# A change to a kernel

A Trainium2 kernel in Tile. Each change is traced through the code before it is run; then its result is given, and at the end why.

## The inputs

From the reference program:

~~~python
D_MODEL = 2048
BATCH = 1
SEQ = 256
DEPTH = 1
MEM_LEN = 256
RMS_EPS = 1e-6
MLSTM_HEADS = 4
MLSTM_WIDTH = D_MODEL // 2
MLSTM_V_DIM = MLSTM_WIDTH // MLSTM_HEADS
MLSTM_QK_DIM = MLSTM_V_DIM // 2
MLSTM_QK_WIDTH = MLSTM_HEADS * MLSTM_QK_DIM
MLSTM_CHUNK = 64
GATE_SOFTCAP = 15.0
RWKV_WIDTH = D_MODEL // 2
RWKV_HEAD = 64
RWKV_HEADS = RWKV_WIDTH // RWKV_HEAD
RWKV_DECAY_RANK = 64
RWKV_A_RANK = 64
RWKV_GATE_RANK = 160
RWKV_GN_EPS = 64e-5
MLSTM_COLS = (MLSTM_QK_WIDTH, MLSTM_QK_WIDTH, MLSTM_WIDTH, MLSTM_WIDTH, MLSTM_HEADS, MLSTM_HEADS)
RWKV_COLS = (RWKV_WIDTH, RWKV_WIDTH, RWKV_WIDTH, RWKV_DECAY_RANK, RWKV_A_RANK, RWKV_GATE_RANK)
MLSTM_TOTAL = sum(MLSTM_COLS)
RWKV_TOTAL = sum(RWKV_COLS)
GATE_TOTAL = 2 * D_MODEL
IN_COLS = MLSTM_TOTAL + RWKV_TOTAL + GATE_TOTAL
XATTN_HEADS = 4
XATTN_HEAD_DIM = 128
XATTN_WIDTH = XATTN_HEADS * XATTN_HEAD_DIM
D_FF = 4 * D_MODEL
CONV_WIDTH = 3
kernel_name = "hybrid_mlstm_rwkv7_gated_xattn_convffn"
~~~

The reference program's inputs, by name, type and shape:

~~~text
x: float32 [1, 256, 2048]
mem: float32 [1, 256, 2048]
mix_pre_norm: float32 [1, 2048]
w_in: float32 [1, 2048, 10536]
mlstm_b_i: float32 [1, 4]
mlstm_b_f: float32 [1, 4]
mlstm_head_norm: float32 [1, 1024]
rwkv_mu: float32 [1, 3360]
rwkv_w0: float32 [1, 1024]
rwkv_w_up: float32 [1, 64, 1024]
rwkv_a0: float32 [1, 1024]
rwkv_a_up: float32 [1, 64, 1024]
rwkv_g_up: float32 [1, 160, 1024]
rwkv_k_k: float32 [1, 1024]
rwkv_k_a: float32 [1, 1024]
rwkv_r_k: float32 [1, 16, 64]
rwkv_ln_g: float32 [1, 1024]
rwkv_ln_b: float32 [1, 1024]
w_branch_a: float32 [1, 1024, 2048]
w_branch_b: float32 [1, 1024, 2048]
w_mix_out: float32 [1, 2048, 2048]
mix_post_norm: float32 [1, 2048]
xattn_pre_norm: float32 [1, 2048]
mem_norm: float32 [1, 2048]
xattn_wq: float32 [1, 2048, 512]
xattn_wkv: float32 [1, 2048, 1024]
xattn_wo: float32 [1, 512, 2048]
xattn_post_norm: float32 [1, 2048]
ffn_pre_norm: float32 [1, 2048]
ffn_w_up: float32 [1, 2048, 16384]
ffn_conv_w: float32 [1, 3, 16384]
ffn_conv_b: float32 [1, 16384]
ffn_w_down: float32 [1, 8192, 2048]
ffn_post_norm: float32 [1, 2048]
~~~

## The kernel

This version passes the check below. Parts that the changes do not touch are left out, as marked.

~~~python
import math
from contextlib import ExitStack
import numpy as np
import concourse.bass as bass
import concourse.tile as tile
from concourse import mybir
F32 = mybir.dt.float32
F32R = mybir.dt.float32r
AF = mybir.ActivationFunctionType
ALU = mybir.AluOpType
AX = mybir.AxisListType
P = 128
D = 2048
S = 256
KD = D // P
EPS = 1e-6
GN_EPS = 64e-5
CAP = 15.0
DECAY = -math.exp(-0.5)
DFF = 8192
_COLS = [
    ("mixg", 16), ("xg", 16), ("mg", 16), ("fg", 16), ("hn", 8), ("mu", 27),
# ... lines 23 to 25 left out
PC = {}
# ... lines 27 to 30 left out
NPAR = _o
_CC = [("id", 128), ("sm", 64), ("im", 64), ("bd", 64)]
CC = {}
# ... lines 34 to 37 left out
NCON = _o
class Meter:
    def __init__(self, eng, fixed, per):
        self.eng, self.fixed, self.per, self.spent = eng, fixed, per, 0.0
    def __getattr__(self, name):
        f = getattr(self.eng, name)
        if name == "dma_start":
            return f
        def call(out, *a, **k):
            n = 1
            for w in out.shape[1:]:
                n *= w
            self.spent += self.fixed + self.per * n
            return f(out, *a, **k)
        return call
class Spread:
    RATE_D, RATE_A, CAP, DEBT = 790.0, 820.0, 1200.0, -700.0
    def __init__(self, act, dve):
        self.act, self.dve = act, dve
        self.bulk, self.back, self.chains = [], [], []
        self.cd = self.ca = 0.0
        self.tick = 0
    def _piece(self, s):
        d0, a0 = self.dve.spent, self.act.spent
        try:
            next(s["gen"])
        except StopIteration:
            s["done"] = True
        self.cd -= self.dve.spent - d0
        self.ca -= self.act.spent - a0
        if s["done"]:
            for l in (self.bulk, self.back, self.chains):
                if s in l:
                    l.remove(s)
    def add(self, gen, chain=0, phase=0, back=False, ahead_of=None):
        s = {"gen": gen, "done": False, "gap": chain, "next": self.tick + phase}
        if ahead_of in self.back:
            self.back.insert(self.back.index(ahead_of), s)
        else:
            (self.chains if chain else self.back if back else self.bulk).append(s)
        return s
    def own(self, gen):
        return {"gen": gen, "done": False}
    def half(self, front=False):
        self.tick += 1
        self.front = front
        self.cd = min(max(self.cd, self.DEBT) + self.RATE_D, self.CAP)
        self.ca = min(max(self.ca, self.DEBT) + self.RATE_A, self.CAP)
        for s in self.bulk[:1] + self.back[:2]:
            if self.cd > 0 and self.ca > 0 and not s["done"]:
                had = self.cd, self.ca
                self._piece(s)
                if (self.cd, self.ca) != had:
                    break
        for s in list(self.chains):
            if self.tick >= s["next"] and self.cd > -700 and self.ca > -700:
                self._piece(s)
                s["next"] = self.tick + s["gap"]
    def until(self, s, ready):
        while not ready():
            self._piece(s)
    def patience(self, s, n):
        for _ in range(n):
            if s["done"]:
                break
            yield
        self.need(s)
    def need(self, s):
        while s and not s["done"]:
            if s in self.bulk:
                self._piece(self.bulk[0])
            elif s in self.back:
                self._piece(self.back[0])
            else:
                self._piece(s)
def layer(tc, d, dbg=None):
    with ExitStack() as ctx:
        ctx.enter_context(tc.manual_schedule())
        _layer(ctx, tc, tc.nc, d, dbg or (lambda n, t: None))
def _layer(ctx, tc, nc, d, dbg):
    act, dve = Meter(nc.scalar, 200.0, 0.83), Meter(nc.vector, 130.0, 1.04)
    pool, pe, sp = nc.gpsimd, nc.tensor, nc.sync
    side = Spread(act, dve)
    cp = ctx.enter_context(tc.tile_pool(name="cp", bufs=1))
    wp = ctx.enter_context(tc.tile_pool(name="wp", bufs=4))
    mp = ctx.enter_context(tc.tile_pool(name="mp", bufs=1))
    pp = ctx.enter_context(tc.tile_pool(name="pp", bufs=4, space=bass.MemoryType.PSUM))
    def U(name, shape=None, dt=F32):
        return mp.tile(shape or [P, 8, S], dt, tag="U", bufs=7, name=name)
    def T2(name, shape=None, dt=F32):
        return mp.tile(shape or [P, 2, S], dt, tag="T2", bufs=6, name=name)
    def big(name, shape=None, dt=F32):
        return mp.tile(shape or [P, KD, S], dt, tag="big", bufs=2, name=name)
    def hT(name):
        return mp.tile([P, 2, KD, S], F32R, tag="hT", bufs=1, name=name)
    def C(name, tag, shape=None, dt=F32):
        return mp.tile(shape or [P, S], dt, tag=tag, bufs=1, name=name)
    def small(name, shape, bufs=2):
        return mp.tile(shape, F32, tag="sm_" + name, bufs=bufs, name=name)
    def acc(name, shape=None):
        return pp.tile(shape or [P, 512], F32, tag="acc", bufs=4, name=name)
    def aux(name, shape=None):
        return pp.tile(shape or [P, 512], F32, tag="aux", bufs=4, name=name)
    def mm(out, lhsT, rhs, start=True, stop=True):
        pe.matmul(out, lhsT, rhs, start=start, stop=stop, skip_group_check=True)
    def keep_warm(n):
        q = aux("warm", [P, P])
        for _ in range(n):
            mm(q, ones.broadcast_to((P, P)), ones.broadcast_to((P, P)))
    x0 = [U("x0"), U("x1")]
    xq = [x0[c // 4][:, c % 4 * 2:c % 4 * 2 + 2] for c in range(8)]
    par = cp.tile([P, NPAR], F32, name="par")
    act.dma_start(par[:, 0:16], d["par"][:, 0:16])
    act.dma_start(par[:, 16:NPAR], d["par"][:, 16:NPAR])
    con = cp.tile([P, NCON], F32, name="con")
    up = C("up", "bg0", [P, 1024])
    def pcol(n, i=0, w=1):
        return par[:, PC[n] + i:PC[n] + i + w]
    def ccol(n, w, o=0):
        return con[:, CC[n] + o:CC[n] + o + w]
    ident = ccol("id", 128)
    E2 = [slice(0, 64), slice(64, 128)]
    mhalf = cp.tile([P, 16], F32, name="mhalf")
    pool.memset(mhalf, -0.5)
    act.activation(mhalf[:, 0:1], mhalf[:, 0:1], AF.Copy)
    epsc = mhalf[:, 15:16]
    pool.memset(epsc, EPS)
    ones = cp.tile([P, 1], F32, name="ones")
    pool.memset(ones, 1.0)
    bones = cp.tile([P, P], F32R, name="bones")
    bf = C("bf", "ysb0", [P, P])
    pool.memset(bf, 0.0)
    for e in range(2):
        pool.memset(bf[E2[e], e * 64:e * 64 + 64], 1.0)
    pool.tensor_copy(bones, bf)
    seg = C("seg", "m1")
    pool.memset(seg, 1.0)
    pool.memset(seg[:, 0:S:64], 0.0)
    om = cp.tile([P, 27], F32, name="om")
    oka = cp.tile([P, 8], F32, name="oka")
    def rstd_of(out, ss, n, eps=EPS):
        v = small("var", [P, 8])[:, 0:out.shape[1]]
        dve.tensor_scalar(v, ss, 1.0 / n, eps, op0=ALU.mult, op1=ALU.add)
        pool.tensor_tensor(out, v, mhalf[:, 0:out.shape[1]], op=ALU.pow)
    def tables(name):
        nc.scalar.preload_act_table_set(name)
        act.spent += 1280.0
    def split(hi, lo, src):
        act.copy(hi, src)
        dve.tensor_sub(lo, src, hi)
    def split_gain(hi, lo, src, g):
        act.activation(hi, src, AF.Identity, scale=g)
        dve.scalar_tensor_tensor(lo, src, g, hi, op0=ALU.mult, op1=ALU.subtract)
    def halves(ap):
        return ap.rearrange("p k (b a) -> p k a b" if len(ap.shape) == 3 else "p (b a) -> p a b", a=2)
    def apart(ap):
        return ap.rearrange("p k (a b) -> p k a b" if len(ap.shape) == 3 else "p (a b) -> p a b", a=2)
    def turns(ap):
        return ap.rearrange("p (a b) -> p b a", a=2)
    def xsplit(hi, lo, src):
        split(apart(hi), apart(lo), halves(src))
    def xsplit_gain(hi, lo, src, g):
        split_gain(apart(hi), apart(lo), halves(src), g)
    def times(out, ps, row):
        if len(ps.shape) == 3:
            row = bc(row, ps.shape[1])
        dve.tensor_mul(apart(out), halves(ps), apart(row))
    def bc(ap, n):
        return ap.unsqueeze(1).broadcast_to((ap.shape[0], n, ap.shape[1]))
    class Stat:
        def __init__(self, name, tag="ysb1", sq="au"):
            self.name, self.tag, self.sq = name, tag, sq
            self.rc = cp.tile([P, 2], F32, name=name + "_c")
            self.n = 0
            self.done = False
        def start(self):
            self.acc = C(self.name, self.tag, [P, 2, S])
        def square(self):
            return C("sq", f"{self.sq}{self.n % 2}", [P, 2, S])
        def add(self, src):
            if self.n == 0:
                self.start()
                act.activation(self.acc, src, AF.Square)
            else:
                q = self.square()
                act.activation(q, src, AF.Square)
                dve.tensor_add(self.acc, self.acc, q)
            self.n += 1
        def fold(self):
            dve.tensor_add(self.acc[:, 0], self.acc[:, 0], self.acc[:, 1])
            self.parts = [self.acc[:, 0]]
        def last(self, src, tag, meanwhile):
            q, sq = aux("st", [P, S]), C("sql", tag, [P, 2, S])
            every = ones.broadcast_to((P, P))
            mm(q, every, self.parts[0], stop=False)
            for j in range(2):
                act.activation(sq[:, j], src[:, j], AF.Square)
                mm(q, every, sq[:, j], start=False, stop=j == 1)
            meanwhile()
            self.root(q)
            self.done = True
        def root(self, q):
            self.rb = cp.tile([P, S], F32, tag="strb", bufs=1, name=self.name + "_b")
            act.activation(self.rb, q, AF.Ln, scale=1.0 / D, bias=epsc)
            act.activation(self.rb, self.rb, AF.Exp, scale=-0.5)
        def column(self):
            q = aux("st", [P, 2])
            for i, v in enumerate(self.parts):
                for t in range(2):
                    mm(q[:, t:t + 1], v[:, t * P:(t + 1) * P], ones, start=(i == 0 and t == 0),
                       stop=(i == len(self.parts) - 1))
            rstd_of(self.rc, q, D)
            self.done = True
        def rows(self, n, m):
            self.fold()
            for _ in range(n):
                yield
            while not side.front:
                yield
            q = aux("st", [P, S])
            mm(q, ones.broadcast_to((P, P)), self.parts[0])
            self.root(q)
            for _ in range(m):
                yield
            self.done = True
        def row(self):
            q = aux("stb", [P, S])
            for t in range(2):
                mm(q[:, t * P:(t + 1) * P], self.rc[:, t:t + 1].broadcast_to((P, P)), ident)
            return q
        def column_of_sums(self, n=1, m=1, front=False):
            self.fold()
            for _ in range(n):
                yield
            while front and not side.front:
                yield
            self.column()
            self.done = False
            for _ in range(m):
                yield
            self.done = True
        def finish(self, n=2):
            yield from self.column_of_sums(n - 1, n, True)
            self.rb = cp.tile([P, S], F32, tag="strb", bufs=1, name=self.name + "_b")
            dve.tensor_copy(self.rb, self.row())
            yield
    blocks = []
    def block(kind, srcs, xs, evac, before=None, cols=512, pool_=None, pre=None, bankwise=False, tail=0,
              two=False, wide=None):
        blocks.append(dict(kind=kind, srcs=srcs, xs=xs, evac=evac, before=before, cols=cols,
                           pool=pool_ or acc, pre=pre, task=None, bankwise=bankwise, tail=tail, two=two, wide=wide is not None, xw=wide))
        return blocks[-1]
    class Feed:
        def __init__(self):
            self.src = [s for b in blocks for s in b["srcs"]]
            self.raw, self.st, self.nd, self.ns, self.nl = {}, {}, 0, 0, 0
            self.sm = wsm
        def dma(self, upto):
            while self.nd <= min(upto, len(self.src) - 1):
                s = self.src[self.nd]
                if self.nd < 8:
                    r = self.sm[self.nd // 4][:, self.nd % 4]
                else:
                    r = wp.tile(list(s.shape), F32, tag="raw", bufs=3, name="raw")
                sp.dma_start(r, s)
                self.raw[self.nd] = r
                self.nd += 1
        def staged(self, name, r):
            w = wp.tile([P, 1024], F32R, tag=name, bufs=5, name=name)
            k, c = r.shape[1:]
            return w[:, 0:k * c].rearrange("p (k c) -> p k c", k=k)
        def hi(self, upto):
            while self.ns <= min(upto, len(self.src) - 1):
                self.dma(self.ns)
                r = self.raw[self.ns]
                wh = self.staged("wh", r)
                nc.scalar.copy(wh, r)
                self.st[self.ns] = [wh, None]
                self.ns += 1
        def first(self):
            r, wh, wl = self.raw.pop(0), self.staged("wh", self.src[0]), self.staged("wl", self.src[0])
            nc.vector.tensor_copy(wh[:, 0], r[:, 0])
            for kj in range(2):
                x_split(0, kj)
                if kj:
                    nc.scalar.copy(wh[:, 1], r[:, 1])
                nc.vector.tensor_sub(wl[:, kj], r[:, kj], wh[:, kj])
            self.st[0] = [wh, wl]
            self.ns = self.nl = 1
        def lo(self, upto):
            self.hi(upto)
            while self.nl <= min(upto, len(self.src) - 1):
                r = self.raw.pop(self.nl)
                wl = self.staged("wl", r)
                nc.vector.tensor_sub(wl, r, self.st[self.nl][0])
                self.st[self.nl][1] = wl
                self.nl += 1
    def tm_products(o, t, c, wx, first, last):
        wh, wl, xh, xl = wx
        t = slice(t // P * P, t // P * P + P)
        wh, wl = (w[:, c:c + 512].rearrange("p (a b) -> p b a", a=2) for w in (wh, wl))
        mm(o, xh[:, t], wh, start=first, stop=False)
        mm(o, xl[:, t], wh, start=False, stop=False)
        mm(o, xh[:, t], wl, start=False, stop=last)
    def run():
# ... lines 343 to 348 left out
        for b in blocks:
# ... lines 350 to 356 left out
            elif b["kind"] == "fm":
                banks = [b["pool"]("fm", [P, 2, S]) for _ in range((nm + 1) // 2 * (1 + b["two"]))]
            else:
                banks = [b["pool"]("tm") for _ in range(2 * (b["cols"] // 512))]
            nk = sum(s.shape[1] for s in b["srcs"]) // (1 + b["two"])
            k = 0
            nt = len(b["srcs"]) if b["bankwise"] else b["tail"]
            if nt:
                b["srcs"], tail = b["srcs"][:-nt], b["srcs"][-nt:]
            for ci, s in enumerate(b["srcs"]):
                second = b["two"] and ci % 2
                if second:
                    k -= s.shape[1]
                if b["pre"]:
                    b["pre"](ci, feed)
                feed.lo(i + 1)
                side.half(True)
                side.more = lambda: feed.hi(i + 2)
                ahead = b["xs"](k)
                feed.lo(i + 3)
                feed.dma(i + 6)
                wh, wl = feed.st.pop(i)
                for kj in range(s.shape[1]):
                    xh, xl = b["xs"](k) if kj else ahead
                    first, last = k == 0, k == nk - 1
                    if b["wide"]:
# ... lines 383 to 387 left out
                    elif b["kind"] == "fm":
                        xh, xl = turns(xh), turns(xl)
                        for m in range(nm):
                            o = banks[second * 2 + m // 2][:, m % 2]
                            a, c = (w[:, kj, m * P:(m + 1) * P] for w in (wh, wl))
                            mm(o, a, xh, start=(first and m % 2 == 0), stop=False)
                            if not (b["two"] and ci == 0 and first):
                                mm(o, a, xl, start=False, stop=False)
                            mm(o, c, xh, start=False, stop=last)
                        if b["two"] and ci == 0 and first:
                            for m in range(nm):
                                mm(banks[m // 2][:, m % 2], wh[:, kj, m * P:(m + 1) * P], xl, start=False, stop=False)
                    else:
                        for g, o in enumerate(banks):
                            tm_products(o, g * P * 512 // b["cols"], g * 512 % b["cols"], (wh[:, kj], wl[:, kj], xh, xl),
                                        first, last)
                            if len(banks) == 4 and g == 1:
                                side.half()
                    k += 1
                    if kj + 1 < s.shape[1] and (not b["wide"] or kj % 2):
                        side.half()
                i += 1
            if nt:
                feed.lo(i + nt - 1)
                steps = []
                for s in tail:
                    w = feed.st.pop(i)
                    for kj in range(s.shape[1]):
                        steps.append((w, kj) + tuple(b["xs"](k)))
                        k += 1
                    i += 1
                for g, o in enumerate(banks):
                    for si, (w, kj, xh, xl) in enumerate(steps):
                        if b["kind"] == "tm":
                            tm_products(o, g * P * 512 // b["cols"], g * 512 % b["cols"], (w[0][:, kj], w[1][:, kj], xh, xl),
                                        False, si == len(steps) - 1)
                        for m in range(2 if b["kind"] == "fm" else 0):
                            a, c = (v[:, kj, (g * 2 + m) * P:(g * 2 + m + 1) * P] for v in w)
                            mm(o[:, m], a, turns(xh), start=(b["bankwise"] and si == 0 and m == 0), stop=False)
                            mm(o[:, m], a, turns(xl), start=False, stop=False)
                            mm(o[:, m], c, turns(xh), start=False, stop=si == len(steps) - 1)
# ... lines 429 to 435 left out
    def W(name, blk):
        return [d[name][blk, c] for c in range(d[name].shape[1])]
# ... lines 438 to 440 left out
    xs0 = lambda k: (hh[:, k], hl[:, k])
    st0 = Stat("st0")
    def x_split(c, j):
        split_gain(hh[:, c * 2 + j], hl[:, c * 2 + j], xq[c][:, j], pcol("mixg", c * 2 + j))
    def x_piece(c):
        for j in range(2):
            x_split(c, j)
    def x_load(c):
        sp.dma_start(xq[c], d["x"][:, c * 2:c * 2 + 2])
    def pre_sm(ci, feed):
# ... lines 451 to 456 left out
        if ci + 3 < 8:
            x_piece(ci + 3)
        else:
            for c in range((ci - 5) * 2, (ci - 5) * 2 + 2):
                st0.add(xq[c])
        if ci == 4:
            sp.dma_start(con, d["con"])
    def pre_r0(ci, feed):
        if ci == 0:
            sp.dma_start(up[0:64], d["w_up"])
        if ci == 1:
            sp.dma_start(up[64:128], d["a_up"])
    M, tasks = {}, {}
    flip = [0]
    def PR():
        flip[0] += 1
        if flip[0] % 2:
            M["pr"] = C("pr", "bg1", [P, 2, 2, S])
        return M["pr"][:, 1 - flip[0] % 2]
    def shiftmix(out, pr, mi, rows=slice(0, P)):
        act.activation(out[rows], pr[rows], AF.Copy, scale=om[rows, mi:mi + 1])
        dve.scalar_tensor_tensor(out[rows, 1:S], pr[rows, 0:S - 1], pcol("mu", mi)[rows], out[rows, 1:S],
                                 op0=ALU.mult, op1=ALU.add)
    def sm_evac(ps):
        dve.tensor_scalar(om, pcol("mu", 0, 27), -1.0, 1.0, op0=ALU.mult, op1=ALU.add)
        dve.tensor_scalar(oka, pcol("ka", 0, 8), -1.0, 1.0, op0=ALU.mult, op1=ALU.add)
        for c in (6, 7):
            st0.add(xq[c])
            yield
        yield from st0.finish(3)
        pr = PR()
        times(pr, ps[0], st0.rb)
        wa, gl = C("wa", "m0"), T2("gl")
        gl0, gl1 = gl[:, 0], gl[:, 1]
# ... lines 491 to 493 left out
        pr = PR()
        times(pr[:, 0], ps[1][:, 0], st0.rb)
        shiftmix(gl1, pr[:, 0], 26, slice(0, 32))
        R = [T2("rows") for _ in range(4)]
        M["rows"] = R
        tasks["gates"] = side.add(gates(), chain=1)
        act.copy(R[0][0:4, 0], pr[32:36, 0])
        act.copy(R[0][0:4, 1], pr[64:68, 0])
        act.activation(wa[0:64], wa[0:64], AF.Tanh)
        tasks["smr"] = side.add(sm_rest(wa, gl0, gl1), back=True)
        yield
    def sm_rest(wa, gl0, gl1):
# ... lines 506 to 538 left out
    cols = cp.tile([P, 8, 4], F32, name="cols")
    enm = cp.tile([P, 2, 4], F32, name="enm")
    IS, YQ, YF = 6, 2, 2
    CI = {(0, 0): 0, (0, 1): 1, (0, 2): 2, (0, 3): 3, (1, 2): 4, (1, 3): 5}
    id4 = cp.tile([4, 4], F32R, name="id4")
    def gates():
        act.copy(id4, con[0:4, 0:4])
        RT = M["rows"]
        R = [RT[i // 2][0:4, i % 2] for i in range(8)]
# ... lines 548 to 568 left out
        bl = b4[:, :, 63]
        wsum = small("wsum", [4, 6, 4], bufs=1)
        mpv = small("mpv", [4, 4], bufs=1)
        csr = {1: R4[2], 2: R4[3], 3: fr}
        def as_they_are(dq):
            for c in range(dq, 2 * (dq // 2) + 2):
                pool.tensor_copy(csr[dq][:, c], cl4[:, c])
# ... lines 576 to 639 left out
    pce = cp.tile([P, 8, 4], F32, name="pce")
    def r_evac(hf):
        def gen(ps):
            if hf == 0:
                M["rr"] = U("rr")
            for g in range(2):
                pr = PR()
                times(pr, ps[g], st0.rb)
                yield
                for j in range(2):
                    p = hf * 4 + g * 2 + j
                    shiftmix(M["rr"][:, p], pr[:, j], p)
                yield
        return gen
    def k_evac(hf):
        def gen(ps):
# ... lines 656 to 659 left out
            for g in range(2):
                pr = PR()
                times(pr, ps[g], st0.rb)
                yield
                for j in range(2):
# ... lines 665 to 667 left out
            for g in range(2):
                tasks["k"] = side.add(k_group(hf * 4 + g * 2), back=True)
            if hf == 1:
                tasks["inv"] = side.add(inverses(), back=True)
        return gen
    def k_group(p0):
        yield from side.patience(tasks["smr"], 60)
        KR, BK, at, lw, rr = M["KR"], M["BK"], M["at"], M["lw"], M["rr"]
        ss = slice(p0, p0 + 2)
        yield from side.patience(tasks["gates"], 60)
        if p0 == 0:
            tables("natural_log_exp_and_others")
        if p0 % 4:
            kt = U("kt", [P, 4, 2, S])
            k2, kk, nr, ep = (kt[:, i] for i in range(4))
        else:
            kt = [C("kt", f"au{i}", [P, 2, 2, S]) for i in range(2)]
            k2, kk, nr, ep = (kt[i // 2][:, i % 2] for i in range(4))
        kr = BK.rearrange("p a c s t -> p a (c s t)")[:, ss, 0:S]
# ... lines 687 to 693 left out
        act.activation(nr, kk, AF.Square)
        q = yield from head_sums("ssk", nr)
        dve.tensor_scalar(nr, q, 1e-24, None, op0=ALU.max)
        act.activation(ep, cum, AF.Exp, scale=DECAY)
# ... lines 698 to 721 left out
    def head_sums(name, v):
        h, l = T2("hsh", dt=F32R), T2("hsl", dt=F32R)
        yield
        split(h, l, v)
        for _ in range(6):
            yield
        q = aux(name, [P, 2, S])
        for j in range(2):
            mm(q[:, j], bones, h[:, j], stop=False)
            mm(q[:, j], bones, l[:, j], start=False)
        return q
    def inverses():
        yield from side.patience(tasks["k"], 60)
        KR, BK = M["KR"], M["BK"]
        flat = lambda v: v.rearrange("p a b -> p (a b)")
        L = C("L", "au0", [P, 32, 32])
# ... lines 738 to 753 left out
        A = C("A", "au1", [P, 32, 32])
# ... lines 755 to 772 left out
        dve.transpose(flat(M["cmt"][:, 1]), flat(Lt))
        M["inv"] = True
        start_rwkv()
        yield
    def start_rwkv():
        if M.get("inv") and ("v", 0) in M and ("v", 1) in M and 0 not in tasks:
            tasks[0] = tasks[1] = side.add(together([rwkv(0), rwkv(1)]), chain=3, phase=4)
    def together(gens):
        while gens:
            for g in list(gens):
                try:
                    next(g)
                except StopIteration:
                    gens.remove(g)
            yield
    def v_evac(hf):
        def gen(ps):
            if hf == 0:
                M["vT"], M["vt"] = U("vT"), U("vt", [P, 2, 1024])
            for g in range(2):
                p0 = hf * 4 + g * 2
                pr = PR()
                times(pr, ps[g], st0.rb)
                yield
                for j in range(2):
# ... lines 798 to 801 left out
            for t in range(2):
# ... lines 803 to 806 left out
                yield
            M["v", hf] = True
            start_rwkv()
            tasks["bon", hf] = side.add(bonus(hf), back=True)
        return gen
    def bonus(hf):
        yield from side.patience(tasks["k"], 60)
        M["bv"] = M["vT"]
        for g in range(2):
            p0 = hf * 4 + g * 2
            q = yield from head_sums("bon", M["rr"][:, p0:p0 + 2])
            dve.tensor_mul(M["bv"][:, p0:p0 + 2], q, M["vT"][:, p0:p0 + 2])
            yield
    T = [cp.tile([P, 4, 64], F32, name=f"T{hf}") for hf in range(2)]
    def rwkv(hf):
        KR, BK = M["KR"], M["BK"]
# ... lines 823 to 826 left out
        def heads():
            for j in range(4):
                for e in range(2):
                    yield j, e
        ysb = None
        for c in range(4):
# ... lines 833 to 837 left out
            if c < 3:
# ... lines 839 to 842 left out
                yield
            au = C("au", f"au{hf}", [P, 2, 2, 4, 64])
            ab, uv = au[:, 0], au[:, 1]
            qs = [aux("gram", [P, 4, 128]) for _ in range(2)]
            for j, e in heads():
# ... lines 848 to 904 left out
            if c < 3:
                pcb = pce[:, p0:p0 + 4, c].unsqueeze(2).broadcast_to((P, 4, 64))
                if c:
                    dve.tensor_add(T[hf], T[hf], q2)
                    dve.tensor_mul(T[hf], T[hf], pcb)
                else:
                    dve.tensor_mul(T[hf], q2, pcb)
            yield
# ... lines 913 to 924 left out
            bg = C("bg", f"bg{hf}", [P, 2, 512])
            sq = bg[:, 0].rearrange("p (a b) -> p a b", a=8)
            act.activation(sq, y, AF.Square)
            var = small("gv", [P, 8])
            dve.tensor_reduce(var, sq, axis=AX.X, op=ALU.add)
            r = small("gr", [P, 8])
            rstd_of(r, var, 64, GN_EPS)
# ... lines 932 to 944 left out
            yield
        M["r", hf] = True
        if ("r", 1 - hf) in M:
            tasks["hb"] = side.add(hb_split(), back=True)
    def q_evac(i):
        def gen(ps):
            if i == 0:
                yield from side.patience(tasks["k"], 12)
                M["qk"] = U("qk")
            qk = M["qk"]
            for g in range(2):
                o = qk[:, i * 4 + g * 2:i * 4 + g * 2 + 2]
                times(o, ps[g], st0.rb)
                yield
            if i == 1:
# ... lines 960 to 970 left out
    def vm_evac(n):
        def gen(ps):
            if n == 0:
                M["vm"] = U("vm", [P, 2, 1024])
            for t in range(2):
                act.activation(M["vm"][:, t, n * 512:(n + 1) * 512], ps[t], AF.Copy, scale=st0.rc[:, t:t + 1])
            yield
        return gen
    def o_evac(n):
        def gen(ps):
            if n == 0:
                side.need(tasks["bon", 1])
                M["so"] = U("so", [P, 2, 1024])
            for t in range(2):
                act.activation(M["so"][:, t, n * 512:(n + 1) * 512], ps[t], AF.Sigmoid, scale=st0.rc[:, t:t + 1])
            yield
            if n == 1:
                yield from mlstm()
        return gen
    def mlstm():
# ... lines 991 to 994 left out
        for t in range(2):
            js = [0] if t == 0 else [0, 1]
            qd = aux("den", [P, 4])
            pws = pw[:, :, 0:128]
# ... lines 999 to 1040 left out
    def hb_split():
        side.need(o1["task"])
        gl0, gl1 = M["gl"]
        gup = [C("gup", f"au{i}", [P, 2, 512]) for i in range(2)]
        for i, w in enumerate(gup):
            pool.dma_start(w[:, 0], d["g_up"][0:128, i * 512:i * 512 + 512])
# ... lines 1047 to 1056 left out
        for p2 in range(4):
            if p2 % 2 == 0:
                w = gup[p2 // 2]
                wh, wl = C("gwh", "bg0", [P, 2, 512], F32R), C("gwl", "bg1", [P, 512], F32R)
                split(wh[:, 0], wl, w[:, 0])
                act.copy(wh[0:32, 1], w[0:32, 1])
# ... lines 1063 to 1074 left out
            dve.tensor_mul(M["bv"][:, s2], M["bv"][:, s2], q)
            split(hb[0][:, s2], hb[1][:, s2], M["bv"][:, s2])
            yield
    def gate_evac(i, cb):
        def gen(ps):
            sg = M["sg", i, cb] = [T2("sg", [P, 512]) for _ in range(2)]
            for t in range(2):
                act.activation(sg[t], ps[t], AF.Sigmoid, scale=st0.rc[:, t:t + 1])
                yield
        return gen
    def br_evac(i, cb):
        def gen(ps):
            sg = M["sg", i, cb]
            if cb == 0 and i == 0:
                M["pa"] = [U("pa0", [P, D]), U("pa1", [P, D])]
            if cb == 0 and i == 1:
                M["mg"] = [big("mgh", dt=F32R), big("mgl", dt=F32R)]
            for t in range(2):
                pa = M["pa"][t][:, cb * 512:cb * 512 + 512]
                if i == 0:
                    dve.tensor_mul(pa, ps[t], sg[t])
                else:
                    dve.tensor_mul(sg[t], ps[t], sg[t])
                    dve.tensor_add(sg[t], sg[t], pa)
                yield
            if i == 0:
                return
            yield
            for t in range(2):
                q = aux("mT", [P, 4, P])
                for j in range(4):
                    pe.transpose(q[:, j], sg[t][:, j * P:(j + 1) * P], ident)
                mg = [apart(M["mg"][j][:, cb * 4:cb * 4 + 4])[:, :, :, t * 64:t * 64 + 64] for j in range(2)]
                split(mg[0], mg[1], halves(q))
                yield
        return gen
    def y_evac(b, st, key, gname):
        def gen(ps):
            if b == 0:
                M[key] = [U("z0"), U("z1")]
            z = M[key][b // 2]
            def carry(g, j):
                m = (b % 2) * 4 + g * 2 + j
                act.activation(z[:, m], ps[g][:, j], AF.Copy, scale=pcol(gname, b * 4 + g * 2 + j))
            late = b == 3 and key == "z2"
            if late:
                st.add(ps[0])
                st.fold()
                for j in range(2):
                    carry(0, j)
                st.last(ps[1], "bg0", lambda: carry(1, 0))
                carry(1, 1)
                yield
                return
            for g in range(2):
                st.add(ps[g])
                for j in range(2):
                    carry(g, j)
                yield
            if b == 3:
                yield from st.column_of_sums()
        return gen
    def part(v, k2):
        return v[k2 // 4][:, (k2 % 4) * 2:(k2 % 4) * 2 + 2]
    class Residual:
        def __init__(self, st, key, st2, hi, lo, gname, early):
            self.a = (st, key, hi, lo, gname)
            self.early, self.stats = early, None
            self.st2, self.ready = st2, 0
            if early:
                self.task = side.add(self.run(), chain=1)
            else:
                self.task = side.own(self.run())
        def run(self):
            st, key, hi, lo, gname = self.a
            z, xr = M[key], M["xr"]
            for _ in range(10):
                if st.done:
                    break
                yield
            while not st.done:
                side._piece(side.bulk[0])
            if self.early:
                rb = st.row()
            else:
                rb = st.rb
                keep_warm(7)
            def parts(i, js=(0, 1)):
                for j in js:
                    k = i * 2 + j
                    act.activation(apart(hi[:, k]), halves(part(xr, i)[:, j]), AF.Identity, scale=pcol(gname, k))
                for j in js:
                    k = i * 2 + j
                    dve.scalar_tensor_tensor(apart(lo[:, k]), halves(part(xr, i)[:, j]), pcol(gname, k), apart(hi[:, k]),
                                             op0=ALU.mult, op1=ALU.subtract)
                self.ready = i + 1
            def scale(i):
                dve.tensor_mul(part(z, i), part(z, i), bc(rb, 2))
            def add(i):
                dve.tensor_add(part(xr, i), part(xr, i), part(z, i))
            if self.early:
                self.task["gap"] = 2
                yield
            a, x = part(z, 0), part(xr, 0)
            for j in range(2):
                dve.tensor_mul(a[:, j], a[:, j], rb)
                dve.tensor_add(x[:, j], x[:, j], a[:, j])
            parts(0)
            scale(1)
            yield
            for i in range(1, 8):
                if i == 1:
                    add(1)
                if i < 7:
                    scale(i + 1)
                    add(i + 1)
                parts(i)
                if i == 1 and not self.early:
                    side.more()
                if i == 6:
                    self.stats = side.add(self.squares(), chain=1)
                yield
        def squares(self):
            for i in range(8):
                self.st2.add(part(M["xr"], i))
                if i < 7:
                    yield
            yield from self.st2.rows(6 if self.early else 2, 1)
        def wait(self, n):
            for _ in range(n):
                if self.stats and self.stats["done"]:
                    break
                yield
            side.need(self.task)
            side.need(self.stats)
        def tile(self, k):
            n = min(k // 2 + (3 if self.early else 2), 8)
            side.until(self.task, lambda: self.ready >= n)
            return self.a[2][:, k], self.a[3][:, k]
    block("fm", [d["w_sm"][c] for c in range(8)], xs0, sm_evac, cols=384, pre=pre_sm)
    for hf in range(2):
        block("fm", W("w_in", hf), xs0, r_evac(hf), pre=pre_r0 if hf == 0 else None)
    for hf in range(2):
        block("fm", W("w_in", 2 + hf), xs0, k_evac(hf))
    for hf in range(2):
        block("fm", W("w_in", 4 + hf), xs0, v_evac(hf))
    def drain_bulk():
        while side.bulk:
            side._piece(side.bulk[0])
    block("fm", W("w_in", 6), xs0, q_evac(0))
    block("fm", W("w_in", 7), xs0, q_evac(1), )
    for n in range(2):
        block("tm", W("w_in", 8 + n), xs0, vm_evac(n))
    for n in range(2):
        o1 = block("tm", W("w_in", 10 + n), xs0, o_evac(n))
    def need_hb():
        for hf in range(2):
            side.need(tasks[hf])
        side.need(tasks["hb"])
    sty = Stat("sty")
    stm = Stat("stm", "ysb0")
    def mem_prep():
        mx = hT("mx")
        M["mh"], M["ml"] = mx[:, 0], mx[:, 1]
        ts = []
        for c in range(10):
            if c % 2 == 0 and c < 8:
                ts.append(C("mem", f"bg{c // 2 % 2}", [P, 4, S]))
                sp.dma_start(ts[c // 2], d["mem"][:, c * 2:c * 2 + 4])
            if c >= 2:
                t = ts[c // 2 - 1][:, c % 2 * 2:c % 2 * 2 + 2]
                for j in range(2):
                    k = c * 2 - 4 + j
                    split_gain(M["mh"][:, k], M["ml"][:, k], t[:, j], pcol("mg", k))
                stm.add(t)
            yield
        yield from stm.finish()
    def start_mem():
        tasks["mem"] = side.add(mem_prep(), chain=3)
    def gated(i, cb, before):
        xs = lambda k: (M[("ha", "hb")[i]][0][:, k], M[("ha", "hb")[i]][1][:, k])
        return block("tm", W("w_br", i * 4 + cb), xs, br_evac(i, cb), before=before)
    AHEAD = 2
    for i in range(2):
        for cb in range(4 + AHEAD):
            if cb >= AHEAD:
                before = None
                if cb == AHEAD:
                    before = need_hb if i else lambda: side.need(o1["task"])
                br = gated(i, cb - AHEAD, before)
            if cb < 4:
                block("tm", W("w_in", 12 + i * 4 + cb), xs0, gate_evac(i, cb))
    br["before"] = start_mem
    def load_x():
        tables("natural_log_exp_and_others")
        M["xr"] = [U("xr0"), U("xr1")]
        for i in range(2):
            sp.dma_start(M["xr"][i], d["x"][:, i * 8:i * 8 + 8])
    def mo_xs(k):
        if k == 12:
            side.need(br["task"])
        return M["mg"][0][:, k], M["mg"][1][:, k]
    for b in range(4):
        block("fm", W("w_mo", b), mo_xs, y_evac(b, sty, "z1", "postg"),
              before=load_x if b == 1 else None)
    stx = Stat("stx")
    mxs = lambda k: (M["mh"][:, k], M["ml"][:, k])
    def start_res1():
        side.need(tasks["mem"])
        M["qh"] = big("qh", dt=F32R), big("ql", dt=F32R)
        M["res"] = Residual(sty, "z1", stx, M["qh"][0], M["qh"][1], "xg", True)
    def kx_evac(ps):
        M["kT"] = [T2("kT") for _ in range(2)]
        for g in range(2):
            times(M["kT"][g], ps[g], stm.rb)
        yield
    def qx_evac(ps):
        yield from M["res"].wait(16)
        while not side.front:
            yield
        M["qT"] = [T2("qT") for _ in range(2)]
        for g in range(2):
            dve.tensor_mul(M["qT"][g], ps[g], bc(stx.rb, 2))
        for _ in range(2):
            yield
        tasks["sm"] = side.add(stagger([softmax(h) for h in range(4)]), chain=1)
    def vx_evac(ps):
        xv = C("xv", "bg0", [P, 2, 512])
        M["xv"] = [xv[:, t] for t in range(2)]
        for t in range(2):
            act.activation(M["xv"][t], ps[t], AF.Copy, scale=stm.rc[:, t:t + 1])
        yield
    def stagger(gens):
        live, left = [], list(gens)
        while live or left:
            if left and side.front:
                live.append(left.pop(0))
            for g in list(live):
                try:
                    next(g)
                except StopIteration:
                    live.remove(g)
            yield
    def softmax(h):
# ... lines 1319 to 1327 left out
        if h == 0:
            M["spr"] = C("spr", "bg1", [P, 2, 2, S])
        pr = M["spr"][:, h % 2]
        ps_ = small("psum", [P, 2])
# ... lines 1332 to 1343 left out
        if h % 2 == 0:
            M["pTs", h // 2] = C("pT", f"au{h // 2}", [P, 2, 2, S])
        M["pT", h] = M["pTs", h // 2][:, h % 2]
        yield
        act.copy(M["pT", h], q)
        yield
    def xo():
        M["oT"] = U("oT", [P, 2, 4, S], F32R)
        for h2 in range(2):
            q = aux("xo", [P, 2, S])
            for j in range(2):
                h = h2 * 2 + j
                for mt in range(2):
                    mm(q[:, j], M["xv"][mt][:, h * P:(h + 1) * P], M["pT", h][:, mt], start=(mt == 0), stop=(mt == 1))
            xsplit(M["oT"][:, 0, h2 * 2:h2 * 2 + 2], M["oT"][:, 1, h2 * 2:h2 * 2 + 2], q)
            yield
    block("fm", W("w_xk", 0), mxs, kx_evac, before=start_res1)
    block("fm", W("w_xq", 0), lambda k: M["res"].tile(k), qx_evac)
    xv = block("tm", W("w_xv", 0), mxs, vx_evac)
    st3 = Stat("st3")
    def need_o():
        side.need(tasks["sm"])
        side.need(xv["task"])
        side.need(side.add(xo()))
    for b in range(4):
        xo3 = block("fm", W("w_xo", b), lambda k: (M["oT"][:, 0, k], M["oT"][:, 1, k]), y_evac(b, st3, "z2", "xpostg"),
              before=need_o if b == 0 else None, bankwise=b == 3)
    stf = Stat("stf")
    def start_ffn():
        side.RATE_D = 650.0
        M["cv"] = C("cv", "ysb0", [P, 4, P])
        act.dma_start(M["cv"], d["conv"])
        side.need(xo3["task"])
        M["fx"] = hT("fx")
        M["res"] = Residual(st3, "z2", stf, M["fx"][:, 0], M["fx"][:, 1], "fg", False)
    M["ac"] = []
    def actile(k):
        while len(M["ac"]) <= (k // 16 if k < 32 else 2 + (k - 32) // 8):
            n = len(M["ac"])
            M["ac"].append(big("ac") if n < 2 else U("ac"))
        return M["ac"][k // 16][:, k % 16] if k < 32 else M["ac"][2 + (k - 32) // 8][:, (k - 32) % 8]
    def fu_evac(b):
        def gen(ps):
# ... lines 1387 to 1389 left out
            def base(i):
                for j in range(2):
                    f = i * 64 + b * 2 + j
                    act.activation(tt[i][j], us[i][:, j], AF.Identity, scale=cv[:, 2, f:f + 1], bias=cv[:, 3, f:f + 1])
            def taps(i):
                for j in range(2):
                    f = i * 64 + b * 2 + j
                    o, u = tt[i][j], us[i][:, j]
                    dve.scalar_tensor_tensor(o[:, 1:S], u[:, 0:S - 1], cv[:, 1, f:f + 1], o[:, 1:S],
                                             op0=ALU.mult, op1=ALU.add)
                    dve.scalar_tensor_tensor(o[:, 2:S], u[:, 0:S - 2], cv[:, 0, f:f + 1], o[:, 2:S],
                                             op0=ALU.mult, op1=ALU.add)
            if b == 0:
                yield from M["res"].wait(30)
                side.add(x_tokens(), chain=6, phase=40)
            dve.tensor_mul(us[0], ps[0], bc(stf.rb, 2))
            yield
            base(0)
            dve.tensor_mul(us[1], ps[1], bc(stf.rb, 2))
            yield
            base(1)
# ... lines 1411 to 1420 left out
    def fw_evac(f):
        def gen(ps):
# ... lines 1423 to 1426 left out
            for i in range(2):
                dve.tensor_add(us[:, i], ps[i][:, 0], lo[:, i])
            dve.tensor_mul(us, us, bc(stf.rb, 2))
            yield
            tt = [C(n, f"{t}{f % 2}") for n, t in (("tg", "m"), ("tu", "mt"))]
# ... lines 1432 to 1444 left out
    def fu_xs(f):
        def xs(k):
            if f == 63 and k == 8:
                asplit(0)
                asplit(2)
            return M["res"].tile(k)
        return xs
    def fu_evac2(ps):
        for b in range(2):
            yield from fu_evac(b)(ps[b * 2:b * 2 + 2])
    block("fm", [w for c in zip(W("w_fu", 0), W("w_fu", 1)) for w in c], fu_xs(0), fu_evac2, before=start_ffn, two=True)
    block("fm", W("w_fu", 2), fu_xs(2), fu_evac(2), pool_=aux)
    for f in range(6, 64):
        fu = block("fm", W("w_fw", f - 6), fu_xs(f), fw_evac(f), cols=256, wide=lambda k: M["fx"][:, :, k])
    M["as"] = {}
    def asplit(k):
        if k not in M["as"]:
            n = k // 2
            a = mp.tile([P, 1024], F32R, tag=f"au{n % 2}", bufs=1, name="as")
            a = a.rearrange("p (i j s) -> p i j s", i=2, j=2)
            a, b_ = a[:, 0], a[:, 1]
            for j in range(2):
                split(a[:, j], b_[:, j], actile((k + j) % 64))
                M["as"][k + j] = (a[:, j], b_[:, j])
        return M["as"][k]
    def ax(n):
        def xs(k):
            kk = n * 64 + k
            if kk == 58:
                side.need(fu["task"])
            if kk == 24:
                load_gain()
            if k % 2 == 0:
                asplit(kk)
                if kk + 2 < 128 and (k < 62 or n == 0):
                    asplit(kk + 2)
            return M["as"].pop(kk)
        return xs
    def x_tokens():
        M["xt"] = []
        for f in range(4):
            if f % 2 == 0:
                M["xt"].append(U("xt", [P, 2, 1024]))
            q = C("xq", f"au{f % 2}", [P, 4, 2, 4, 32])
            flat = q.rearrange("p k t b i -> p (k t b i)")
            for i in range(2):
# ... lines 1491 to 1499 left out
    def load_gain():
        end = mp.tile([P, 2, 2, 1024], F32, tag="hT", bufs=1, name="end")
        M["gain"], M["z3", 1] = end[:, 0].rearrange("p t c -> p (t c)"), end[:, 1]
        sp.dma_start(M["gain"], d["fpg"].partition_broadcast(P))
    ssq = small("ssq", [P, 2, 4], bufs=1)
    rco = small("rco", [P, 2], bufs=1)
    def fd_evac(n):
        def gen(ps):
# ... lines 1508 to 1510 left out
            def squares(g):
                jk = T2("jk", [P, 512])
                act.activation(jk, ps[g], AF.Square, accum_out=ssq[:, g // 2, n * 2 + g % 2:n * 2 + g % 2 + 1])
            def gain(g):
                c = slice(g % 2 * 512, g % 2 * 512 + 512)
                dve.tensor_mul(z[:, g // 2, c], ps[g], M["gain"][:, n * 1024 + c.start:n * 1024 + c.stop])
            def finish(t):
                ss = small("sso", [P, 1], bufs=2)
                dve.tensor_reduce(ss, ssq[:, t], axis=AX.X, op=ALU.add)
                rstd_of(rco[:, t:t + 1], ss, D)
            def result(t, c, eng, a=0, n=512):
                f = slice(c % 2 * 512 + a, c % 2 * 512 + a + n)
                x, z_ = M["xt"][c // 2][:, t, f], M["z3", c // 2][:, t, f]
                dve.scalar_tensor_tensor(x, z_, rco[:, t:t + 1], x, op0=ALU.mult, op1=ALU.add)
                eng.dma_start(d["out"][t, :, c * 512 + a:c * 512 + a + n], x)
# ... lines 1526 to 1552 left out
    for n in range(2):
        block("tm", W("w_fd", n), ax(n), fd_evac(n), cols=1024, pool_=acc if n else aux,
              tail=4 if n else 0)
    run()
    drain_bulk()
def _blocks(w, cols):
    k, n = w.shape
    kp = 1024 // cols
    return np.ascontiguousarray(w.reshape(k // (P * kp), kp, P, n // cols, cols).transpose(3, 0, 2, 1, 4))
def _pairs(w):
    return w.reshape(w.shape[0], -1, 256, 2).transpose(0, 1, 3, 2).reshape(w.shape)
def _ptile(v):
    return np.ascontiguousarray(v.reshape(-1, P).T)
def constants():
    con = np.zeros((P, NCON), np.float32)
    i = np.arange(P)
    con[:, CC["id"]:CC["id"] + 128] = np.eye(P)
    j = np.arange(64)
    con[:, CC["sm"]:CC["sm"] + 64] = (i % 64)[:, None] < j[None]
    con[:, CC["im"]:CC["im"] + 64] = (i % 64)[:, None] <= j[None]
    con[:, CC["bd"]:CC["bd"] + 64] = (i % 64)[:, None] // 32 == j[None] // 32
    return con
def prepare(i):
# ... lines 1576 to 1580 left out
    par = np.zeros((P, NPAR), np.float32)
    def put(n, v, rows=P):
        par[:rows, PC[n]:PC[n] + v.shape[1]] = v
    put("postg", _ptile(f["mix_post_norm"][0]))
    put("xpostg", _ptile(f["xattn_post_norm"][0]))
# ... lines 1586 to 1625 left out
def kernel(**inputs):
    import concourse.bacc as bacc
    from concourse.bass_utils import run_bass_kernel_spmd
    arrays = {f"in_{k}_dram": np.ascontiguousarray(v) for k, v in prepare(inputs).items()}
    nc = bacc.Bacc("TRN2", target_bir_lowering=False, num_devices=1, dynamic_dma_scratch_size=8192)
    d = {k[3:-5]: nc.dram_tensor(k, v.shape, mybir.dt.from_np(v.dtype), kind="ExternalInput").ap()
         for k, v in arrays.items()}
    d["out"] = nc.dram_tensor("out_0_dram", (2, P, D), F32, kind="ExternalOutput").ap()
    with tile.TileContext(nc) as tc:
        layer(tc, d)
    r = run_bass_kernel_spmd(nc, [arrays], core_ids=[0])
    return np.asarray(r.results[0]["out_0_dram"]).reshape(1, S, D)
~~~

## The check

Each version is built for the chip and then run in the instruction-level simulator with its race detector on. The run must end, and the outputs must be finite and agree with the reference within bounds. A version can fail by a data race, a semaphore race, a deadlock, NaN or inf, wrong values, a read of memory that it has not written, or a refusal by the build. The simulator fills memory that was never written with NaN and refuses most reads of bytes that still belong to an earlier tile. Tile gives a tile its slot at its first write; tiles of one tag take their slots in the order in which the code first writes them, while other ready work may be reordered; a deadlock over slots is found when the kernel is built. The race detector takes semaphore waits and drains, with what follows from them, as order. Queue order serves between TensorE's matmuls and transposes, except in the row-tile case below; on another engine it does not order a compute instruction's write after an earlier compute instruction's read, whatever the distance. It also counts as data races, when nothing orders them, two engines on one PSUM bank and 32-partition quadrant, reads included; two matmuls from different row tiles of one tiling mode into one bank and quadrant; and two Pool instructions in which different Q7 cores both read or both write the same 16 partitions, the cores being counted from each operand's start partition. A wait on an engine's compute instruction covers its earlier compute instructions. Most reads of SBUF or PSUM bytes last written under another tensor's name are refused, padding included.

## Change 1, to the kernel above

~~~diff
--- before.py
+++ after.py
@@ -248,11 +248,11 @@
                        stop=(i == len(self.parts) - 1))
             rstd_of(self.rc, q, D)
             self.done = True
-        def rows(self, n, m):
+        def rows(self, n, m, front=True):
             self.fold()
             for _ in range(n):
                 yield
-            while not side.front:
+            while front and not side.front:
                 yield
             q = aux("st", [P, S])
             mm(q, ones.broadcast_to((P, P)), self.parts[0])
@@ -1132,7 +1132,7 @@
                     carry(g, j)
                 yield
             if b == 3:
-                yield from st.column_of_sums()
+                yield from st.rows(1, 0, False)
         return gen
     def part(v, k2):
         return v[k2 // 4][:, (k2 % 4) * 2:(k2 % 4) * 2 + 2]
@@ -1154,10 +1154,8 @@
                 yield
             while not st.done:
                 side._piece(side.bulk[0])
-            if self.early:
-                rb = st.row()
-            else:
-                rb = st.rb
+            rb = st.rb
+            if not self.early:
                 keep_warm(7)
             def parts(i, js=(0, 1)):
                 for j in js:
~~~

### Trace

1. The hunks in order.
 - `Stat.rows` gains `front=True`, which guards the `while` on `side.front`. The existing caller `rows(6 if self.early else 2, 1)` keeps the old behaviour.
 - `y_evac`, `b == 3`: `st.column_of_sums()` becomes `st.rows(1, 0, False)`. It touches an aux bank `st [P, 256]` and a new tile `sty_b` under tag `strb` (`cp`, `bufs=1`, [P, 256] fp32). `sty.rc` is no longer written.
 - `Residual.run`: `rb` is always `st.rb`. The aux tile `stb` disappears from the early case, and `keep_warm(7)` stays for the late one.

2. Which blocks reach the new call? `late = b == 3 and key == "z2"` returns before it, so only `sty` with `z1` gets there. Trace: g = 0 and g = 1 call `st.add`, with a yield each. Then `fold()` sums `acc[:, 0]` and `acc[:, 1]`, one yield follows, `front` is False so no wait, one matmul goes into `q`, then `root(q)`. With m = 0, `self.done = True` is set in that same piece. The generator ends, and `while not st.done: side._piece(side.bulk[0])` can drive it to the end. No Python loop spins here.

3. Are the new operands legal and written? `mm(q, ones.broadcast_to((P, P)), self.parts[0])` is the fp32 form that `stx` and `stf` already take; `parts` is set by `fold`. `root` has ScalarE read PSUM and write SBUF, with `epsc` as a [P, 1] bias. The output is [P, 256], 1024 bytes per partition, in one bank. Ln and Exp share the set that `load_x` preloads by name; the Trainium skill lists both in `natural_log_exp_and_others`. The value is (mean square + eps)^-0.5 broadcast over partitions, the same quantity that `row()` rebuilt from `rc`. Shapes agree: `dve.tensor_mul(a[:, j], a[:, j], rb)` takes [P, 256], and `bc(rb, 2)` gives [P, 2, 256]. No value fault.

4. Does anything still read `sty.rc`? `row()` is called in `finish`, which uses st0 and stm. `vm_evac`, `o_evac` and `gate_evac` read `st0.rc`; `vx_evac` reads `stm.rc`. Nothing printed reads `sty.rc`, so that closes.

5. Tag `strb` has one slot. Its tiles are `st0_b` and `stm_b` from `finish`, `stx_b` and `stf_b` from `rows`, `st3_b` from `last`, and now `sty_b`. Is any other one alive when `sty_b` is first written?
 - Write of `stm_b`: `mem_prep` ends with `yield from stm.finish()`, which runs `dve.tensor_copy(self.rb, self.row())`. `start_mem` starts it before the last `w_br` block, and `start_res1` forces `side.need(tasks["mem"])` before the `w_xk` block.
 - Last read of `stm_b`: `times(M["kT"][g], ps[g], stm.rb)` in `kx_evac`, the evacuation of the `w_xk` block. It can be emitted only after that block's matmuls.
 - Write of `sty_b`: the evacuation of `w_mo` block 3, which is consumed as a side task while `w_xk` is multiplied.

6. Trips through `w_xk`: 2048 rows at two k-tiles per chunk give 8 chunks and 16 `side.half` calls. The residual is a chain with gap 1. It tries 10 times on `st.done`, then forces the bulk head until done. So Ln and Exp into `sty_b` are emitted by about the eleventh half, and the residual's `dve.tensor_mul(a[:, j], a[:, j], rb)` follows soon after. `kx_evac` comes after the sixteenth half. The emission order is therefore `stm_b` write, `sty_b` write, `sty_b` read, `stm_b` read.

7. Could the slot be free early? `stm_b` is released only after all its accessors, the two `times` in `kx_evac` included. `sty_b` needs that slot at its Ln. Chain of waits: the Ln waits for the DVE `times` of `kx_evac`; that one waits for the `w_xk` matmuls; later chunks of those need `nc.scalar.copy(wh, r)`, queued on ScalarE behind the Ln. The DVE multiply on `sty_b` also stands ahead of `times` on VectorE. The Trainium skill calls the ScalarE and VectorE queues strict FIFO, so each path closes a cycle.

8. Might the order be the reverse, with `sty_b` first written before `stm_b`? The tail of `run` is left out, so the exact point where the evacuation is added is unseen. In that case `start_res1` completes `mem_prep` before constructing the residual, so `stm_b`'s write would precede `sty_b`'s readers, which exist only inside that residual. The two lifetimes still cross, with one slot. On VectorE the `stm_b` copy would wait for residual multiplies queued behind it. The cycle survives either order.

9. Was the old code free of this? `column` wrote `rc`, its own tile, and `row()` used aux PSUM. The next `strb` tile was `stx_b`, written from `squares` after all eight residual pieces, with `kx_evac` at the bulk head meanwhile. So the crossing is new.

10. Remaining places: `aux` loses a tile and gains none net, since `column` also used one `st`. `keep_warm(7)` still runs for the late residual only. Neither carries a fault.

11. Weighing: values and operands hold, but `stm_b` and `sty_b` overlap in a tag of one slot, with the first's reader queued behind the second's write and readers. The forecast is a deadlock over slots, met when the kernel is built.

Verdict before the run: it deadlocks (chance of passing: 4 in 100).

### Result

The version deadlocked.

~~~text
DeadlockException: Deadlock detected!
Tile sty_b_7719 (needed by I-7720, InstActivation from kernel.py::51) is waiting for a slot of tag 'strb' of pool 'cp' (bufs=1); all of that tag's slots are held by stm_b_7187.
Tile raw_7738 (needed by I-7739, InstDMACopy from kernel.py::302) is waiting for a slot of tag 'raw' (without tag= or offset=, a tile's tag is its name) of pool 'wp' (bufs=3); all of that tag's slots are held by raw_7628, raw_7667, raw_7703.
If the tiles on a line above must be live at the same time, raise bufs= for their tag or give some of them another tag.
  line 1632, in kernel: with tile.TileContext(nc) as tc:
~~~

## Trying a fix

Steps 5 to 7 found this: I-7720, likely the Ln in `root`, needs `sty_b_7719` while `stm_b_7187` holds the one `strb` slot; `raw_7738` is likely downstream. A repair needs other storage; after `fold`, `sty.acc[:, 1]` is idle until `stx` starts, so no space is added.

~~~diff
--- before.py
+++ after.py
@@ -237,6 +237,6 @@
             self.root(q)
             self.done = True
-        def root(self, q):
-            self.rb = cp.tile([P, S], F32, tag="strb", bufs=1, name=self.name + "_b")
+        def root(self, q, rb=None):
+            self.rb = rb if rb is not None else cp.tile([P, S], F32, tag="strb", bufs=1, name=self.name + "_b")
             act.activation(self.rb, q, AF.Ln, scale=1.0 / D, bias=epsc)
             act.activation(self.rb, self.rb, AF.Exp, scale=-0.5)
@@ -257,5 +257,5 @@
             q = aux("st", [P, S])
             mm(q, ones.broadcast_to((P, P)), self.parts[0])
-            self.root(q)
+            self.root(q, None if front else self.acc[:, 1])
             for _ in range(m):
                 yield
~~~

`sty` no longer takes a `strb` slot. Its accumulator now lives until `scale(7)`, emitted at i = 6 before `squares` is added, so `stx` under `ysb1` waits only on earlier work. The Ln overwrites a half that `fold` has read, which Tile orders. The root of `stx` still comes about a dozen halves after `kx_evac` becomes available. Left-out users of `ysb1` are the remaining risk, a small one. Chance of passing: 90 in 100.

The patched version passed the check.

The pass confirms that `sty` needs no `strb` slot and that no left-out `ysb1` user stood in the way; the patched version was not run on a chip. The patch cures the fault and keeps the whole change. It gives up an early release of the `ysb1` slot, which `stx` now gets after `scale(7)`, and it ties the place of the row to `front`. Raising `bufs` of `strb` in `root` and `finish` would need 1024 more bytes per partition, more than the pools of this kernel leave free; it was not run. The try's "needs other storage" is too strong, since writing the row of `sty` only after `kx_evac` would also keep the two tiles apart; that was not run either. The try's count of about a dozen halves rests on the left-out part of `run`.

## Why change 1 failed

The rule is one slot per live tile of a `bufs=1` tag; it comes from the `cp.tile` line in `root` and from the check's text. By its name, `manual_schedule` keeps the written order on each engine, and the deadlock fits that: a reader that depends on work written behind a waiting instruction, or behind one that depends on it, cannot free that instruction's slot. Before the change `sty` used `column` and `st.row()`, that is `rc` and PSUM, and took no `strb` slot.

On a chip. The build stops while the instructions are being ordered, so no program exists and nothing reaches a chip.

On a chip. The build stops while the instructions are being ordered, so no program exists and nothing reaches a chip.

The trace in hindsight. The forecast was right, and step 7 decided it. The message does not say which of its two paths closed the cycle. The ScalarE path needs the Ln earlier than step 6's latest point: `feed.lo(i + 3)` has staged all eight `w_xk` chunks before the eleventh half. The VectorE path holds at either point. Recounted, these hold: 8 chunks and 16 `side.half` calls for `w_xk` in step 6, and the five other `strb` tiles in step 5.

Steps 5 and 6 place the `sty` evacuation within `w_xk`, which rests on the left-out part of `run`. The message settles the order of the two tiles: `stm_b` holds and `sty_b` waits. Step 8's reverse order did not occur, so its "The cycle survives either order" is untested. Step 7 cites the engine FIFO; at build, where no queue runs, the written order appears to do the same work.

To carry over. When a change makes another object allocate from a tag, list that tag's live tiles at the new first write. If they hold all of its slots, check whether the last use of the tile that must give way depends on work queued behind that write, or behind an instruction that waits for it, on any engine.
